# A change to a kernel

A Trainium2 kernel in raw Bass. Each change is traced through the code before it is run; then its result is given, and at the end why.

## The inputs

From the reference program:

~~~python
D_MODEL = 2048
BATCH = 1
SEQ = 256
DEPTH = 1
DEC_BATCH = 8
DEC_SEQ = 8
PAST_LEN = 2048
PAGE_SIZE = 128
MIX_WIDTH = D_MODEL
LRU_WIDTH = MIX_WIDTH // 2
LRU_HEADS = 8
LRU_BLOCK = LRU_WIDTH // LRU_HEADS
CONV_W = 4
LRU_C = 8.0
ATTN_WIDTH = MIX_WIDTH - LRU_WIDTH
HEAD_DIM = 128
N_HEADS = ATTN_WIDTH // HEAD_DIM
N_KV_HEADS = 2
GROUP = N_HEADS // N_KV_HEADS
WINDOW = 128
ROPE_THETA = 10000.0
D_FF = 5504
N_MOD = 9
EPS = 1e-6
NEG = -1e30
IN_SPLITS = (LRU_WIDTH, 2 * LRU_WIDTH, 2 * LRU_WIDTH + N_HEADS * HEAD_DIM,
             2 * LRU_WIDTH + (N_HEADS + N_KV_HEADS) * HEAD_DIM)
IN_COLS = 2 * LRU_WIDTH + (N_HEADS + 2 * N_KV_HEADS) * HEAD_DIM
kernel_name = 'hymba_rglru_swa_macaron_step'
_drawn_inputs = setup_inputs
def setup_inputs(seed: int = 0) -> dict:
    key = jax.random.key(seed)
    ks = iter(jax.random.split(key, 40))
    f32 = jnp.float32
    L = DEPTH
    def nrm(shape, scale):
        return jax.random.normal(next(ks), shape, f32) * scale
    u = jax.random.uniform(next(ks), (L, LRU_WIDTH), f32, 0.9, 0.999)
    return {
        'x_prompt': nrm((BATCH, SEQ, D_MODEL), 1.0),
        'x_sample': nrm((DEC_BATCH, DEC_SEQ, D_MODEL), 1.0),
        'c_prompt': nrm((BATCH, D_MODEL), 1.0),
        'c_sample': nrm((DEC_BATCH, D_MODEL), 1.0),
        'state_conv': nrm((L, DEC_BATCH, CONV_W - 1, LRU_WIDTH), 1.0),
        'state_lru': nrm((L, DEC_BATCH, LRU_WIDTH), 0.5),
        'cache_k_win': nrm((L, DEC_BATCH, WINDOW, N_KV_HEADS, HEAD_DIM), 1.0),
        'cache_v_win': nrm((L, DEC_BATCH, WINDOW, N_KV_HEADS, HEAD_DIM), 1.0),
        'ada_w': nrm((L, D_MODEL, N_MOD * D_MODEL), 0.5 * D_MODEL ** -0.5),
        'ada_b': nrm((L, N_MOD * D_MODEL), 0.02),
        'norm_ffn1': 1.0 + nrm((L, D_MODEL), 0.05),
        'norm_mix': 1.0 + nrm((L, D_MODEL), 0.05),
        'norm_ffn2': 1.0 + nrm((L, D_MODEL), 0.05),
        'ffn1_w_gate': nrm((L, D_MODEL, D_FF), D_MODEL ** -0.5),
        'ffn1_w_up': nrm((L, D_MODEL, D_FF), D_MODEL ** -0.5),
        'ffn1_w_down': nrm((L, D_FF, D_MODEL), D_FF ** -0.5),
        'w_in': nrm((L, D_MODEL, IN_COLS), D_MODEL ** -0.5),
        'conv_w': nrm((L, CONV_W, LRU_WIDTH), CONV_W ** -0.5),
        'conv_b': nrm((L, LRU_WIDTH), 0.02),
        'lru_w_a': nrm((L, LRU_HEADS, LRU_BLOCK, LRU_BLOCK), LRU_BLOCK ** -0.5),
        'lru_b_a': nrm((L, LRU_HEADS, LRU_BLOCK), 0.02),
        'lru_w_x': nrm((L, LRU_HEADS, LRU_BLOCK, LRU_BLOCK), LRU_BLOCK ** -0.5),
        'lru_b_x': nrm((L, LRU_HEADS, LRU_BLOCK), 0.02),
        'lru_lambda': jnp.log(u) - jnp.log1p(-u),
        'attn_sinks': nrm((L, N_HEADS), 1.0),
        'w_out': nrm((L, MIX_WIDTH, D_MODEL), MIX_WIDTH ** -0.5),
        'ffn2_w_gate': nrm((L, D_MODEL, D_FF), D_MODEL ** -0.5),
        'ffn2_w_up': nrm((L, D_MODEL, D_FF), D_MODEL ** -0.5),
        'ffn2_w_down': nrm((L, D_FF, D_MODEL), D_FF ** -0.5),
        'norm_final': 1.0 + nrm((D_MODEL,), 0.05),
    }
def setup_inputs(seed=0):
    import zlib
    import numpy as np
    out = dict(_drawn_inputs(seed))
    spreads = {}
    factors = {'norm_ffn1': 7.835, 'norm_ffn2': 7.506, 'lru_b_a': 8.0, 'lru_b_x': 8.0, 'attn_sinks': 8.0}
    for name, (base, spread) in spreads.items():
        noise = np.random.default_rng([zlib.crc32(name.encode()), seed]).standard_normal(out[name].shape)
        drawn = base * np.exp(spread * noise) if base else spread * noise
        out[name] = __import__('jax').numpy.asarray(drawn.astype(out[name].dtype))
    for name, factor in factors.items():
        out[name] = (out[name] * factor).astype(out[name].dtype)
    return out
~~~

## The kernel

This version passes the check below. Parts that the changes do not touch are left out, as marked.

~~~python
from contextlib import ExitStack
import concourse.bass as bass
from concourse import mybir
ALU = mybir.AluOpType
ACT = mybir.ActivationFunctionType
AX = mybir.AxisListType
F32 = mybir.dt.float32
F32R = mybir.dt.float32r
P = 128
D = 2048
KB = D // P
SEQ = 256
NB = 8
DS = 8
SAMP = NB * DS
T = SEQ + SAMP
NC_ = NB + 1
D_FF = 5504
FB = D_FF // P
CB = 8
# ... lines 21 to 29 left out
N_MOD = 9
# ... lines 31 to 39 left out
ACC = 4
TU = 2 * TAIL * P
QUARTERS = 4
PASSES, E = 8, 2
U_F1 = 0
G_F1 = 0
# ... lines 46 to 52 left out
G_MIX = G_C1 + (CHUNKS - 1) * CH_G + TAIL_G
# ... lines 54 to 88 left out
MIX_ORDER, MIX_KIND, MIX_GROUP, GATE_GROUP, MIX_FREED = mixer_plan()
# ... lines 90 to 104 left out
Y_ORDER, Y_BANK, Y_DONE = tail_plan()
# ... lines 106 to 120 left out
def build(nc, io):
    ctx = ExitStack()
    with ctx:
        def sb(name, shape, dt=F32):
            return ctx.enter_context(nc.sbuf_tensor(name, shape, dt))
        def sem(name):
            return ctx.enter_context(nc.semaphore(name))
# ... lines 128 to 132 left out
        with nc.sbuf_tensor("h_hi", [P, KB, T], F32R) as h_hi, nc.sbuf_tensor("h_lo", [P, KB, T], F32R) as h_lo:
            pass
        h_free = sb("h_free", [P, 2 * KB * T])
        mod = sb("mod", [P, N_MOD * KB, NC_])
# ... lines 137 to 141 left out
        with nc.sbuf_tensor("a_hi", [P, CB, T], F32R) as a_hi, nc.sbuf_tensor("a_lo", [P, CB, T], F32R) as a_lo:
# ... lines 143 to 154 left out
        at = 2 * CB * T
        silu_g, at = carve(at, 2, T)
        prod, at = carve(at, 2, T)
        xn, at = carve(at, 3, T)
        h_samp, at = carve(at, KB, SAMP)
        mod_row, at = carve(at, 256)
        rstd, at = carve(at, T)
        rms_t = rstd
        sum_sq, at = carve(at, T)
        diag, _ = carve(at, 3, P)
# ... lines 165 to 170 stand in the diff
        prm_tok, _ = carve(ffn_end, 5, P)
        y_tok, _ = carve(0, 3, D)
        mix, at = carve(0, KB, T)
        k_t, at = carve(at, NKV, T)
        swapped, at = carve(at, T)
        ck_t, at = carve(at, NB, P)
        q_p, at = carve(at, GRP, SEQ)
        q_s, at = carve(at, NB, GRP, DS)
        tok, at = carve(at, 5, NKV, P)
        score, at = carve(at, 3 * P)
        probs_t, at = carve(at, 3 * P)
        rope_c, rope_s = score[:, 0:T], probs_t[:, 0:T]
        v_t, _ = carve(at, NKV, T)
        xb_p, at = carve(at, 3 + SEQ)
        xb_s, at = carve(at, NB, 3 + DS)
        xc2, at = carve(at, 2, T)
        yf, at = carve(at, T)
        gel, at = carve(at, T)
        th_r, at = carve(at, T)
        th_x, at = carve(at, T)
        root = th_r
        a_p, at = carve(at, SEQ)
        a_s, at = carve(at, NB, 1 + DS)
        u_p, at = carve(at, SEQ)
        u_s, at = carve(at, NB, 1 + DS)
        hs_p, at = carve(at, SEQ)
        hs_s, at = carve(at, NB, 1 + DS)
        st, at = carve(at, 288)
        at = early = max(at, ffn_end)
        tables, at = carve(at, 2 * 3 * P + 4 + 2 * T)
        ck_tok, at = carve(at, NB, P)
        cv_tok, at = carve(at, NB, P)
        w_a, at = carve(at, GRP, P)
        w_x, at = carve(at, GRP, P)
# ... lines 205 to 228 left out
        eps = small[:, 78:79]
        warm = small[:, 79:80]
# ... lines 231 to 244 left out
        dve_freed = sem("dve_freed")
        act_freed = sem("act_freed")
        c_in, prm_in, ident_in, tables_in = map(sem, ("c_in", "prm_in", "ident_in", "tables_in"))
        x_in = [sem(f"x_in{t}") for t in range(3)]
        ck_in, cv_in, gates_in, sinks_in = map(sem, ("ck_in", "cv_in", "gates_in", "sinks_in"))
        set_up = sem("set_up")
        prod_ready = sem("prod_ready")
        c_silu, c_turned, prm_turned, c_ready, prm_ready = map(sem, ("c_silu", "c_turned", "prm_turned", "c_ready", "prm_ready"))
# ... lines 253 to 259 stand in the diff
        mod_half = sem("mod_half")
        mod_done = sem("mod_done")
        x_done = sem("x_done")
        squared = sem("squared")
        summed = sem("summed")
        ms_ready, rms_ready, rstd_ready = sem("ms_ready"), sem("rms_ready"), sem("rstd_ready")
        samp_scaled = sem("samp_scaled")
        scale_ready = sem("scale_ready")
        xn_ready, h_hi_ready, h_ready = map(sem, ("xn_ready", "h_hi_ready", "h_ready"))
        samp_ready, samp_hi_ready, samp_lo_ready = map(sem, ("samp_ready", "samp_hi_ready", "samp_lo_ready"))
        silu_ready, a_hi_ready, a_ready = map(sem, ("silu_ready", "a_hi_ready", "a_ready"))
# ... lines 271 to 336 left out
        def _(sp):
# ... lines 338 to 465 left out
            for n, col in list(enumerate(MIX_ORDER))[4:]:
# ... lines 467 to 471 left out
                if n == 12:
# ... lines 473 to 475 left out
                    for b in range(NB):
                        rows = slice(b * DS, (b + 1) * DS)
                        sp.dma_start(io['v_sample'][0, b, WIN - DS:], tok[rows, 2]).then_inc(tok_stored, 16)
                        sp.dma_start(io['k_sample'][0, b, WIN - DS:], tok[rows, 4]).then_inc(tok_stored, 16)
# ... lines 480 to 490 left out
            sp.wait_ge(h_ready, 3 * KB)
# ... lines 492 to 495 left out
            for q in range(4):
                cols = slice(4 * q * P, 4 * (q + 1) * P)
                for t in Y_ORDER[q]:
                    who, count = Y_DONE[q, t]
                    if q == 3 and who == "A":
                        continue
                    sp.wait_ge(y_copied if who == "A" else y_copied_2, count)
# ... lines 503 to 508 left out
        def _(pe):
# ... lines 510 to 514 left out
            def free_bank(g, gturns, freed_before=0):
                if g - ACC - freed_before >= 0 or gturns is not None:
                    pe.wait_ge(dve_freed, plus(g - ACC + 1 - freed_before, gturns, ACC))
# ... lines 518 to 523 left out
            def mod_unit(part, group):
# ... lines 525 to 527 left out
                else:
                    pe.wait_ge(mod_landed[part], mod_count(group))
# ... lines 530 to 575 left out
            def sum_of_squares(n, group=None, between=None):
# ... lines 577 to 579 left out
                for part in range(ahead):
                    mod_unit(part, group)
                pe.wait_ge(squared, (n - 1) * KB + KB)
                mm(psum[:, B_NORM, 0:T], ones, sq[:, (KB - 1) % 2, :], start=False, stop=True).then_inc(ms_ready, 1)
                for part in range(ahead, MODS):
                    mod_unit(part, group)
                between()
                for part in range(MODS - 2):
                    mod_unit(part, group + 1)
                mod_turn(group)
                for part in range(MODS - 2, MODS):
                    mod_unit(part, group + 1)
# ... lines 592 to 610 left out
            for part in range(4, MODS):
                mod_unit(part, 0)
            pe.wait_ge(prm_ready, 1)
            mod_turn(0)
            warm_up(B_LAST, WARM_HEAD)
            def pass_unit(e, i):
                u = 4 * e + i
                g = G_F1 + 4 * u
                arrive(u, None)
                if u == 0:
                    pe.wait_ge(x_moved, X_MOVES)
                    order = [(j, m) for j in range(E) for m in range(4)]
                else:
                    order = [(j, m) for m in range(4) for j in range(E)]
                for n, (j, m) in enumerate(order):
                    k = E * e + j
                    if u == 0 or m == 0:
                        pe.wait_ge(h_ready, k + 1)
                    if j == 0 and m % 2 == 0:
                        free_bank(g + m + 1, None)
                    last = products(bank(g + m), u, j, 4 * P, m * P, h_hi[:, k, :], h_lo[:, k, :], j == 0, j == E - 1)
                    if (j, m) == (E - 1, 0) and i == 2 and e < PASSES - 1:
                        for part in range(MODS):
                            mod_unit(part, e + 1)
                    if (j, m) == (E - 1, 1):
                        last.then_inc(pair_done, 1)
                        if i == 2 and e < PASSES - 1:
                            mod_turn(e + 1)
                last.then_inc(unit_done, 1)
            for e in range(PASSES):
                for i in range(4):
                    pass_unit(e, i)
            def project(u, turns, g, gturns, h0, freed_before=0):
                out = bank(g)
                for half in range(2):
# ... lines 646 to 648 left out
                    for j in range(HB):
                        k = half * HB + j
                        pe.wait_ge(h_ready, h0 + k + 1)
                        last = products(out, u + half, j, P, 0, h_hi[:, k, :], h_lo[:, k, :], k == 0, k == KB - 1)
                    last.then_inc(unit_done, 1)
            def side_by_side(u, turns, out, h0):
                for half in range(2):
                    for w in range(2):
                        arrive(u + 2 * half + w, turns)
                    for j in range(HB):
                        k = half * HB + j
                        pe.wait_ge(h_ready, h0 + k + 1)
                        for w in range(2):
                            last = products(out[w], u + 2 * half + w, j, P, 0, h_hi[:, k, :], h_lo[:, k, :], k == 0, k == KB - 1)
                            if j == HB - 1:
                                last.then_inc(unit_done, 1)
            def four_blocks(u, out, h0, half_done=None):
# ... lines 666 to 670 left out
                for j in range(Q):
                    pe.wait_ge(h_ready, h0 + j + 1)
# ... lines 673 to 677 left out
                for q in range(1, QUARTERS):
                    for w in range(2):
# ... lines 680 to 686 left out
                        else:
                            for j in range(Q):
                                pe.wait_ge(h_ready, h0 + q * Q + j + 1)
# ... lines 690 to 692 left out
            def ffn(u0, g0, h0, a0, freed_before, with_mod):
# ... lines 694 to 705 left out
                def down_eight(u, turns, g, gturns, a_before, group):
# ... lines 707 to 709 left out
                    for n in range(8):
                        arrive(u, turns)
                        free_bank(g, gturns, freed_before)
                        for j in range(CB):
                            pe.wait_ge(a_ready, a_before + (j + 1))
# ... lines 715 to 728 left out
                def down_with_groups(u, g):
                    for n in range(KB):
# ... lines 731 to 736 left out
                        for j in range(CB):
                            pe.wait_ge(a_ready, j + 1)
# ... lines 739 to 742 left out
                def tail(u, g):
# ... lines 744 to 746 left out
                    for n in range(KB // 2):
# ... lines 748 to 750 left out
                        for j in range(TAIL):
                            pe.wait_ge(a_ready, a0 + 4 * CB + j + 1)
# ... lines 753 to 791 left out
            def mix_free_bank(n):
                g = MIX_GROUP[n]
                freed_sem, count = MIX_FREED[g - ACC - G_MIX] if g - ACC >= G_MIX else ("V", g - ACC + 1)
                pe.wait_ge(dve_freed if freed_sem == "V" else act_freed, count)
# ... lines 796 to 799 left out
            def token_major(kv):
                pe.wait_ge(rope_done, kv + 1)
                pe.wait_ge(dve_freed, MIX_FREED[2 + kv][1])
# ... lines 803 to 882 left out
            def gates(kv, h):
# ... lines 884 to 887 left out
                for k, w in enumerate((w_a, w_x)):
                    g = GATE_GROUP[head] + k
                    freed_sem, count = MIX_FREED[g - ACC - G_MIX]
                    pe.wait_ge(dve_freed if freed_sem == "V" else act_freed, count)
# ... lines 892 to 919 left out
            with pe.Fori(0, 4) as i:
                for half, blocks in ((0, (0, 1)), (0, (2, 3)), (1, (0, 1)), (1, (2,)), (1, (3,))):
# ... lines 922 to 926 left out
                    for j in range(HB):
                        n = half * HB + j
                        pe.wait_ge(h_ready, 2 * KB + n + 1)
# ... lines 930 to 941 left out
            def turn_y(q):
                for i, t in enumerate(Y_ORDER[q]):
# ... lines 944 to 950 left out
                    if n >= 7:
                        who, count = Y_DONE[(n - 7) // 3, Y_ORDER[(n - 7) // 3][(n - 7) % 3]]
                        pe.wait_ge(y_copied if who == "A" else y_copied_2, count)
# ... lines 954 to 972 left out
        def _(act):
            run = nc.scalar.activation
            chained = [0]
            def chain(instruction):
                chained[0] += 1
                instruction.then_inc(act_chain, 1)
                act.wait_ge(act_chain, chained[0])
            def split(u, turns=None):
                n = unit_floats(u)
                act.wait_ge(landed[u % RAW], plus(16 * (u // RAW + 1), turns, 16))
                run(hi_slot(u)[:, 0:n], raw_slot(u)[:, 0:n], ACT.Copy).then_inc(hi_done, 1)
            def finished(u, turns=None):
                act.wait_ge(unit_done, plus(u + 1, turns, RAW))
            def copy_mod():
                run(mod_row, psum[:, B_MOD, 0:256], ACT.Copy).then_inc(mod_row_ready, 1)
            act.dma_start(c_tok[0:1, :], io['c_prompt']).then_inc(c_in, 16)
            act.dma_start(c_tok[1:NC_, :], io['c_sample']).then_inc(c_in, 16)
            act.wait_ge(c_in, 32)
            run(c_tok[0:NC_, :], c_tok[0:NC_, :], ACT.Silu).then_inc(c_silu, 1)
            def square(m, n, ready, count):
                act.wait_ge(ready, count)
# ... lines 994 to 996 left out
            def root_table():
                run(warm, eps, ACT.Sqrt)
            def rms(n):
                act.wait_ge(ms_ready, n)
                run(rms_t, psum[:, B_NORM, 0:T], ACT.Sqrt, bias=eps, scale=1.0 / D).then_inc(rms_ready, 1)
            def modulate(n, sh, first, end, u=None):
                for k in range(first, end):
                    if u is not None and k in EARLY:
                        finished(u + EARLY.index(k))
                        split(u + EARLY.index(k) + SPLIT)
                    act.wait_ge(xn_ready, n * KB + k + 1)
                    run(h_hi[:, k, 0:SEQ], xn[:, k % 3, 0:SEQ], ACT.Identity,
                        bias=mod[:, KB * sh + k, 0:1]).then_inc(h_hi_ready, 1)
                    part = sample_part(n, k)
                    if part is not None:
                        number, end_k = part
                        act.wait_ge(samp_ready, number)
                        run(h_hi[:, k:end_k, SEQ:T], h_samp[:, k:end_k, :], ACT.Copy).then_inc(samp_hi_ready, 1)
            act.wait_ge(set_up, SET_UP)
            def copy_group(group):
                act.wait_ge(mod_used, group * MODS + MODS)
                copy_mod()
            scrap = (h_lo[:, 0:8, 0:256], h_lo[:, 8:KB, 0:256], h_hi[:, 8:KB, 0:256])
            for t in range(3):
                act.wait_ge(x_in[t], 16)
                if t == 2:
                    act.wait_ge(blank, 1)
                run(scrap[t], x_tok[:, t, :].rearrange("p (a n) -> p a n", n=256), ACT.Square,
                    accum_out=ms_tok[:, t:t + 1]).then_inc(first_squares, 1)
# ... lines 1026 to 1033 stand in the diff
                run(h_hi[:, k, 0:SEQ], x_first[:, k, :], ACT.Identity, scale=mod[:, KB + k, 0:1],
                    bias=mod[:, k, 0:1]).then_inc(h_hi_ready, 1)
                if k == 0:
                    act.wait_ge(samp_ready, 1)
                    run(h_hi[:, 0:E, SEQ:T], h_samp[:, 0:E, :], ACT.Copy).then_inc(samp_hi_ready, 1)
# ... lines 1039 to 1069 stand in the diff
                def up_pair(u, turns, g, group):
                    if group is not None:
                        copy_group(group)
                    for n in range(8):
                        finished(u, turns)
                        if n % 4 == 2:
                            silu(g + n // 4 * 2, n // 4)
                        split(u + SPLIT, turns)
                        u += 1
                def down_eight(u, turns, group):
                    if group is not None:
                        copy_group(group)
                    for n in range(8):
                        finished(u, turns)
# ... lines 1084 to 1092 left out
                def tail(u, g):
                    for s in range(TAIL):
                        for n in range(4):
                            finished(u)
# ... lines 1097 to 1101 left out
                    for n in range(KB // 2):
                        finished(u)
# ... lines 1104 to 1106 left out
                def last_down(u, group):
                    if group is not None:
                        copy_group(group)
                    for n in range(KB):
# ... lines 1111 to 1114 left out
                        if norm == 3:
                            run(x[:, n, :], x[:, n, :], ACT.Copy, scale=final_norm[:, n:n + 1]).then_inc(xg_ready, 1)
# ... lines 1117 to 1119 left out
                if with_mod:
                    for n in range(KB):
                        if n % 4 == 0:
                            copy_group(8 + n // 4)
                        if n == 6:
                            act.wait_ge(sp_ready, 1)
                            run(sp_e, sp_e, ACT.Exp, scale=-1.0).then_inc(sp_exp, 1)
# ... lines 1127 to 1159 left out
            def evacuate(n):
# ... lines 1161 to 1163 left out
                if kind in "kq":
# ... lines 1165 to 1168 left out
                    run(swapped[64:128, :], src[0:64, :], ACT.Copy).then_inc(swapped_ready, 1)
                if kind == "x":
# ... lines 1171 to 1173 left out
                    run(xb_s[:, :, 3:3 + DS], sample(src), ACT.Copy).then_inc(act_freed, 1)
# ... lines 1175 to 1179 left out
            def gate_tanhs(kv, h):
# ... lines 1181 to 1184 left out
                run(th_r, bank(GATE_GROUP[head]), ACT.Tanh, scale=0.5, bias=half_ba[:, head:head + 1]).then_inc(act_freed, 1)
                run(th_x, bank(GATE_GROUP[head] + 1), ACT.Tanh, scale=0.5, bias=half_bx[:, head:head + 1]).then_inc(act_freed, 1)
            def gate_functions(kv, h):
# ... lines 1188 to 1193 left out
                run(root, root, ACT.Sqrt, scale=-0.25).then_inc(gate_acts, 1)
            def gelu_tanh(head):
                act.wait_ge(gel_z, head + 1)
                run(gel, gel, ACT.Tanh, scale=GELU_C).then_inc(gel_t, 1)
            def copy_cached_keys(kv, half):
                act.wait_ge(ck_turned, 2 * kv + half + 1)
                run(ck_t[:, 4 * half:4 * half + 4, :], psum[:, B_PT, :].rearrange("p (b n) -> p b n", n=P),
                    ACT.Copy).then_inc(ck_ready, 1)
            def copy_probs(kv, t):
                act.wait_ge(pt_turned, 6 * kv + t + 1)
                if t < GRP:
                    run(probs_t, psum[:, B_PT, 0:3 * P], ACT.Copy).then_inc(pt_copied, 1)
                else:
                    run(probs_t[:, 0:P], psum[:, B_PT, 0:P], ACT.Copy)
                    run(probs_t[0:SAMP, P:2 * P], psum[0:SAMP, B_PT, P:2 * P], ACT.Copy).then_inc(pt_copied, 1)
            def copy_values(kv, t):
                act.wait_ge(o_ready, 6 * kv + t + 1)
                if t < GRP:
                    run(mix[:, LH + GRP * kv + t, 0:SEQ], psum[:, B_O, 0:SEQ], ACT.Copy).then_inc(o_copied, 1)
# ... lines 1213 to 1235 left out
            def operand(first, end):
                for k in range(first, end):
                    run(h_hi[:, k - LH, :], mix[:, k, :], ACT.Copy).then_inc(h_hi_ready, 1)
            def early_operand():
                act.wait_ge(lru_done, LH - 1)
                for k in range(LH - 1):
                    run(h_hi[:, LH + k, :], mix[:, k, :], ACT.Copy).then_inc(early_hi, 1)
# ... lines 1243 to 1291 left out
            run(h_hi[:, KB - 1, :], mix[:, LH - 1, :], ACT.Copy).then_inc(h_hi_ready, LH)
# ... lines 1293 to 1316 left out
            run(st_rows[0:32, 2 * P:3 * P], psum[0:32, B_PT, 2 * P:3 * P], ACT.Copy).then_inc(st_copied, 1)
# ... lines 1318 to 1320 left out
            for t in range(3):
                rows = P if t < 2 else SAMP
                last = run(rstd_tok[0:rows, t:t + 1], psum[0:rows, B_LAST, t:t + 1], ACT.Sqrt, bias=ms_tok[0:rows, t:t + 1],
                           scale=1.0 / D)
            last.then_inc(tok_rms, 1)
            act.wait_ge(tok_rstd, 1)
            for q in range(4):
                for i, t in enumerate(Y_ORDER[q]):
                    if Y_DONE[q, t][0] == "A":
                        act.wait_ge(y_turned, 3 * q + i + 1)
                        rows = P if t < 2 else SAMP
                        run(y_tok[0:rows, t, 4 * q * P:4 * (q + 1) * P], psum[0:rows, Y_BANK[q, t], :], ACT.Copy,
                            scale=rstd_tok[0:rows, t:t + 1]).then_inc(y_copied, 1)
# ... lines 1334 to 1337 left out
        def _(dve):
            v = nc.vector
            chained = [0]
            def chain(instruction):
                chained[0] += 1
                instruction.then_inc(dve_chain, 1)
                dve.wait_ge(dve_chain, chained[0])
            def split(u, turns=None):
                n = unit_floats(u)
                dve.wait_ge(hi_done, plus(u + 1, turns, RAW))
                v.tensor_tensor(lo_slot(u)[:, 0:n], raw_slot(u)[:, 0:n], hi_slot(u)[:, 0:n],
                                ALU.subtract).then_inc(lo_done, 1)
            def finished(u, turns=None):
                dve.wait_ge(unit_done, plus(u + 1, turns, RAW))
# ... lines 1352 to 1355 left out
            def add_pairs(group):
                blk = slice(E * group, E * (group + 1))
                at = mod[:, 0:2 * KB, :].rearrange("p (h k) n -> p h k n", h=2)[:, :, blk, :]
                bias = prm[:, C_ADAB:C_ADAB + 2 * KB].rearrange("p (h k) -> p h k", h=2)[:, :, blk]
                add_sums(group, at, bias)
            def add_sums(group, at, bias):
# ... lines 1362 to 1364 left out
                v.tensor_tensor(at, src[:, 0], bias, ALU.add).then_inc(mod_half, 1)
                dve.wait_ge(mod_half, group + 1)
                v.tensor_tensor(at, at, src[:, 1], ALU.add).then_inc(mod_done, 1)
            v.memset(x_tok[SAMP:P, 2, :], 0.0).then_inc(blank, 1)
            v.memset(c_t[:, :, NC_:32], 0.0)
            def copy_c():
                dve.wait_ge(c_turned, 1)
                src = psum[:, 5, 0:NC_ * KB].rearrange("p (k c) -> p k c", c=NC_)
                v.tensor_copy(c_t[:, :, 0:NC_], src).then_inc(c_ready, 1)
            def scale(n, vector, k0, blocks, groups):
                at = mod[:, KB * vector + k0:KB * vector + k0 + blocks, :]
                w = prm[:, C_NORM + KB * n + k0:C_NORM + KB * n + k0 + blocks].unsqueeze(2).broadcast_to((P, blocks, NC_))
                dve.wait_ge(mod_done, groups)
                v.scalar_tensor_tensor(out=at, in0=at, scalar=1.0, in1=w, op0=ALU.add, op1=ALU.mult).then_inc(scale_ready, 1)
            def normed(n, sc, k):
                dve.wait_ge(rstd_ready, n + 1)
                dve.wait_ge(scale_ready, k // E + 1 if n == 0 else PASSES + n)
                if k >= 3:
                    dve.wait_ge(h_ready, H_BASE[n] + k - 2)
                v.scalar_tensor_tensor(out=xn[:, k % 3, 0:SEQ], in0=x[:, k, 0:SEQ], scalar=mod[:, KB * sc + k, 0:1],
                                       in1=rstd[:, 0:SEQ], op0=ALU.mult, op1=ALU.mult).then_inc(xn_ready, 1)
            def lo_part(n, sh, k):
                part = sample_part(n, k)
                if part is not None:
                    number, end_k = part
                    dve.wait_ge(samp_hi_ready, number)
                    v.tensor_tensor(h_lo[:, k:end_k, SEQ:T], h_samp[:, k:end_k, :], h_hi[:, k:end_k, SEQ:T],
                                    ALU.subtract).then_inc(samp_lo_ready, 1)
                    dve.wait_ge(samp_lo_ready, number)
                dve.wait_ge(h_hi_ready, H_BASE[n] + k + 1)
                v.scalar_tensor_tensor(out=h_lo[:, k, 0:SEQ], in0=xn[:, k % 3, 0:SEQ], scalar=mod[:, KB * sh + k, 0:1],
                                       in1=h_hi[:, k, 0:SEQ], op0=ALU.add, op1=ALU.subtract).then_inc(h_ready, 1)
            def samples(n, sh, k):
# ... lines 1398 to 1403 left out
                v.tensor_tensor(out, out, mod[:, KB * sh + k:KB * sh + end_k, 1:NC_].unsqueeze(3).broadcast_to((P, blocks, NB, DS)),
                                ALU.add).then_inc(samp_ready, 1)
# ... lines 1406 to 1408 left out
            def modulate(n, sc, sh, first, end, u=None):
                if n:
                    reciprocal(n)
                for k in range(first, end + 2):
                    if u is not None and k - 1 in EARLY:
                        finished(u + EARLY.index(k - 1))
                        split(u + EARLY.index(k - 1) + SPLIT)
                    if n and k - 2 >= first:
                        lo_part(n, sh, k - 2)
                        if k == 2:
                            samples(n, sh, 1)
                    if k < end:
                        normed(n, sc, k)
                        if n and k % Q == 0:
                            samples(n, sh, k)
                    if n == 0 and k - 2 >= first:
                        lo_part(n, sh, k - 2)
# ... lines 1426 to 1431 left out
            def lru_constants():
# ... lines 1433 to 1437 left out
                chain(v.reciprocal(sp_q, sp_q))
                chain(v.tensor_tensor(sp_e, sp_e, sp_q, ALU.mult))
                chain(v.tensor_tensor(sp_s, sp_e, sp_e, ALU.mult))
                chain(v.tensor_scalar(sp_q, sp_s, 1.0 / 15, None, ALU.mult))
                for odd in (13, 11, 9, 7, 5, 3):
                    chain(v.scalar_tensor_tensor(out=sp_q, in0=sp_q, scalar=1.0 / odd, in1=sp_s, op0=ALU.add, op1=ALU.mult))
                chain(v.scalar_tensor_tensor(out=sp_q, in0=sp_q, scalar=1.0, in1=sp_e, op0=ALU.add, op1=ALU.mult))
                chain(v.tensor_scalar(sp_s, lam, -1.0, 0.0, ALU.mult, ALU.max))
                chain(v.scalar_tensor_tensor(out=sp_s, in0=sp_q, scalar=2.0, in1=sp_s, op0=ALU.mult, op1=ALU.add))
# ... lines 1447 to 1467 left out
                v.tensor_scalar(diag[:, t, :], ident[:, :], rstd_tok[:, t:t + 1], None, ALU.mult).then_inc(diag_ready, 1)
            dve.wait_ge(root_spread, 1)
            v.tensor_copy(rstd, psum[:, 5, 0:T]).then_inc(rstd_ready, 1)
            dve.wait_ge(rstd_ready, 1)
            dve.wait_ge(x_moved, X_MOVES)
            v.tensor_tensor(h_samp[:, 0:E, :], x[:, 0:E, SEQ:T], rstd[:, SEQ:T].unsqueeze(1).broadcast_to((P, E, SAMP)),
                            ALU.mult).then_inc(first_scaled, 1)
# ... lines 1475 to 1500 stand in the diff
                u = 4 * e + i
                g = G_F1 + 4 * u + 2 * pair
                src = psum[:, g % ACC:g % ACC + 2, 0:T]
                blk = slice(i // 2 * 4 + 2 * pair, i // 2 * 4 + 2 * pair + 2)
                sums = part[:, i % 2, blk, :]
                if pair == 0:
                    dve.wait_ge(pair_done, u + 1)
                else:
                    finished(u)
                if e == 0:
                    v.tensor_copy(sums, src).then_inc(dve_freed, 2)
# ... lines 1512 to 1552 stand in the diff
                src = bank(g)
                v.scalar_tensor_tensor(out=xm[:, 0:SEQ], in0=src[:, 0:SEQ], scalar=gate[:, 0:1], in1=xm[:, 0:SEQ],
                                       op0=ALU.mult, op1=ALU.add)
                v.tensor_tensor(sample(prod[:, g % 2, :]), sample(src), gate[:, 1:NC_].unsqueeze(2).broadcast_to((P, NB, DS)),
                                ALU.mult).then_inc(dve_freed, 1)
                dve.wait_ge(dve_freed, before + 1)
                v.tensor_tensor(xm[:, SEQ:T], xm[:, SEQ:T], prod[:, g % 2, SEQ:T], ALU.add).then_inc(x_done, 1)
            def ffn(u0, g0, a0, vector, freed_before, with_mod):
                def hidden(step, g, gturns, block_of, count):
                    dve.wait_ge(silu_ready, count + 1)
                    v.scalar_tensor_tensor(out=prod[:, step % 2, :], in0=silu_g[:, step % 2, :], scalar=0.5,
                                           in1=bank(g + 1), op0=ALU.mult, op1=ALU.mult).then_inc(dve_freed, 2)
                    dve.wait_ge(dve_freed, plus(g + 2 - freed_before, gturns, ACC))
                    dst_hi = a_hi[:, bass.ds(block_of, 1), :].rearrange("p a n -> p (a n)")
                    dst_lo = a_lo[:, bass.ds(block_of, 1), :].rearrange("p a n -> p (a n)")
                    v.tensor_copy(dst_hi, prod[:, step % 2, :]).then_inc(a_hi_ready, 1)
                    dve.wait_ge(a_hi_ready, count + 1)
                    v.tensor_tensor(dst_lo, prod[:, step % 2, :], dst_hi, ALU.subtract).then_inc(a_ready, 1)
                def up_pair(u, turns, g, gturns, first_block, count, group):
                    for n in range(8):
                        finished(u, turns)
                        if n % 4 == 2:
                            finished(u + 1, turns)
                            hidden(n // 4, g, gturns, first_block + n // 4, count + n // 4)
# ... lines 1577 to 1581 left out
                def down_eight(u, turns, g, gturns, m, group, last=None):
                    for n in range(8):
                        finished(u, turns)
# ... lines 1585 to 1664 left out
            def evacuate(n):
                kind, kv, h = MIX_KIND[n]
                src = bank(MIX_GROUP[n])
                if kind == "v":
                    v.tensor_copy(v_t[:, kv, :], src).then_inc(dve_freed, 1)
                if kind in "kq":
# ... lines 1671 to 1673 left out
                    v.tensor_tensor(rope_s, swapped, sin, ALU.mult).then_inc(dve_freed, 1)
                    dve.wait_ge(dve_freed, MIX_FREED[MIX_GROUP[n] - G_MIX][1])
                    if kind == "k":
                        v.tensor_tensor(k_t[:, kv, :], rope_c, rope_s, ALU.add).then_inc(rope_done, 1)
                    else:
                        v.tensor_tensor(q_p[:, h, :], rope_c[:, 0:SEQ], rope_s[:, 0:SEQ], ALU.add)
                        v.tensor_tensor(q_s[:, :, h, :], sample(rope_c), sample(rope_s), ALU.add).then_inc(rope_done, 1)
# ... lines 1681 to 1736 left out
            def softmax_head(kv, t):
# ... lines 1738 to 1740 left out
                v.scalar_tensor_tensor(out=score[:, 0:n], in0=psum[:, B_SCORE, 0:n], scalar=SCALE, in1=mask,
                                       op0=ALU.mult, op1=ALU.add).then_inc(masked, 1)
# ... lines 1743 to 1783 left out
            def operand(first, end):
                for k in range(first, end):
                    if k < LH - 1:
                        dve.wait_ge(early_hi, k + 1)
                    else:
                        dve.wait_ge(h_hi_ready, 2 * KB + (k + LH) % KB + 1)
                    slot = (k + LH) % KB
                    v.tensor_tensor(h_lo[:, slot, :], mix[:, k, :], h_hi[:, slot, :], ALU.subtract).then_inc(h_ready, 1)
# ... lines 1792 to 1843 left out
            v.tensor_scalar(ms_tok[:, 0:2], psum[:, B_NORM, 0:2], 1.0 / D, EPS, ALU.mult, ALU.add).then_inc(tok_part, 1)
            v.tensor_scalar(ms_tok[0:SAMP, 2:3], psum[0:SAMP, B_NORM, 2:3], 1.0 / D, EPS, ALU.mult, ALU.add).then_inc(tok_part, 1)
# ... lines 1846 to 1857 left out
        def _(pool):
            g = nc.gpsimd
            chained = [0]
            def chain(instruction):
                chained[0] += 1
                instruction.then_inc(pool_chain, 1)
                pool.wait_ge(pool_chain, chained[0])
            g.memset(ones, 1.0).then_inc(set_up, 1)
            g.memset(eps, EPS).then_inc(set_up, 1)
# ... lines 1867 to 1891 left out
            def load_gates(kv):
                heads = slice(GRP * kv, GRP * (kv + 1))
                pool.dma_start(w_a, io['lru_w_a'][0, heads].rearrange("h i j -> i h j")).then_inc(gates_in, 16)
                pool.dma_start(w_x, io['lru_w_x'][0, heads].rearrange("h i j -> i h j")).then_inc(gates_in, 16)
            def add_squares(n, end, sc=None):
                for m in range(end):
# ... lines 1898 to 1902 left out
                    else:
                        pool.wait_ge(summed, SUMMED[n] + m)
                        g.tensor_tensor(sum_sq, sum_sq, sq[:, m % 2, :], ALU.add).then_inc(summed, 1)
                    if sc is not None and m % Q == Q - 1:
                        scaled_samples(sc, m // Q).then_inc(samp_scaled, 1)
            def vec(at, k):
                return mod[:, KB * at + k:KB * at + k + Q, 1:NC_].unsqueeze(3).broadcast_to((P, Q, NB, DS))
            def scaled_samples(sc, q):
                k = q * Q
                out = h_samp[:, k:k + Q, :].rearrange("p k (b s) -> p k b s", s=DS)
                return g.tensor_tensor(out, x[:, k:k + Q, SEQ:T].rearrange("p k (b s) -> p k b s", s=DS), vec(sc, k), ALU.mult)
            def scale_samples():
                pool.wait_ge(rstd_ready, 1)
                pool.wait_ge(first_scaled, 2)
                g.tensor_tensor(h_samp[:, E:KB, :], x[:, E:KB, SEQ:T],
# ... lines 1918 to 1924 stand in the diff
                    vectors = [mod[:, KB * at + k:KB * at + k + E, 1:NC_].unsqueeze(3).broadcast_to((P, E, NB, DS))
                               for at in (sc, sh)]
                    chain(g.tensor_tensor(out, out, vectors[0], ALU.mult))
                    g.tensor_tensor(out, out, vectors[1], ALU.add).then_inc(samp_ready, 1)
            def squares_and_samples(n, sc):
                pool.wait_ge(scale_ready, PASSES + n)
                add_squares(n, KB - 1, sc)
                pool.wait_ge(squared, (n - 1) * KB + KB)
# ... lines 1933 to 1938 stand in the diff
            pool.wait_ge(mod_used, 16 * MODS)
            load_cached_keys(0)
            pool.wait_ge(mod_used, 18 * MODS)
            load_cached_values(0)
            pool.wait_ge(mod_used, 20 * MODS)
            load_gates(0)
            for n, (new, old) in enumerate((('k_sample', 'cache_k_win'), ('v_sample', 'cache_v_win'))):
                pool.wait_ge(mod_used, (22 + 2 * n) * MODS)
                pool.dma_start(io[new][0, :, 0:WIN - DS].rearrange("b s h d -> b (s h d)"),
                               io[old][0, :, DS:WIN].rearrange("b s h d -> b (s h d)")).then_inc(cache_stored, 16)
            squares_and_samples(1, 4)
            conv_state = prm[:, C_SCONV:C_SCONV + NB * 3 * LH].rearrange("p (b j k) -> p b j k", j=3, k=LH)
# ... lines 1951 to 1960 left out
            def save_state(head):
                pool.wait_ge(lru_done, head + 1)
                g.tensor_copy(new_lru_s[:, :, head], hs_s[:, :, DS])
                g.tensor_copy(new_lru_p[:, head:head + 1], hs_p[:, SEQ - 1:SEQ]).then_inc(state_saved, 1)
            for head in range(LH):
# ... lines 1966 to 1970 left out
                chain(g.tensor_scalar(gel, gel, 0.044715, 1.0, ALU.mult, ALU.add))
                g.tensor_tensor(gel, gel, yf, ALU.mult).then_inc(gel_z, 1)
                pool.wait_ge(gel_t, head + 1)
                chain(g.tensor_scalar(gel, gel, 1.0, None, ALU.add))
# ... lines 1975 to 2029 left out
~~~

## The check

Each version is built for the chip and then run in the instruction-level simulator with its race detector on. The run must end, and the outputs must be finite and agree with the reference within bounds. A version can fail by a data race, a semaphore race, a deadlock, NaN or inf, wrong values, a read of memory that it has not written, or a refusal by the build. The simulator fills memory that was never written with NaN and refuses most reads of bytes that still belong to an earlier tile.

## Change 1, to the kernel above

~~~diff
--- before.py
+++ after.py
@@ -165,6 +165,7 @@
         sq, at = carve(at, 2, T)
         mod_raw_2, ffn_end = carve(at, MODS // 2, UNIT)
         part, _ = carve(0, 2, CB, T)
+        prods = (prod, xn[:, 0:2, :], silu_g, prod)
         x_tok, _ = carve(0, 3, D)
         x_first, _ = carve(2 * CB * T, E, SEQ)
         c_tok, _ = carve(3 * D, D)
@@ -253,7 +254,7 @@
         x_turned, x_moved = sem("x_turned"), sem("x_moved")
         first_squares, first_rms, first_root, diag_ready, root_spread = map(
             sem, ("first_squares", "first_rms", "first_root", "diag_ready", "root_spread"))
-        all_scaled, pair_done = sem("all_scaled"), sem("pair_done")
+        all_scaled, pair_done, pool_prod = sem("all_scaled"), sem("pair_done"), sem("pool_prod")
         blank, first_scaled = sem("blank"), sem("first_scaled")
         mod_row_ready = sem("mod_row_ready")
         mod_turned = sem("mod_turned")
@@ -1026,8 +1027,8 @@
             root_table()
             act.wait_ge(first_squares, 3)
             run(rstd_tok, ms_tok, ACT.Sqrt, bias=eps, scale=1.0 / D).then_inc(first_rms, 1)
+            copy_group(0)
             split(0)
-            copy_group(0)
             act.wait_ge(scale_ready, 1)
             act.wait_ge(first_scaled, 2)
             for k in range(E):
@@ -1039,31 +1040,47 @@
             for u in range(1, 3):
                 split(u)
             def silu_pair(n):
-                if n:
-                    act.wait_ge(prod_ready, n)
                 act.wait_ge(dve_freed, G_F1 + 4 * (4 * (PASSES - 1) + n // 2 * 2) + 2 * (n % 2) + 2)
-                run(silu_g, part[:, 0, 2 * n:2 * n + 2, :], ACT.Silu).then_inc(silu_ready, 2)
-            for e in range(PASSES):
-                u, last = 4 * e, e == PASSES - 1
-                if last:
-                    silu_pair(0)
-                    silu_pair(1)
+                blk = part[:, 0, 2 * n:2 * n + 2, :]
+                run(blk, blk, ACT.Silu).then_inc(silu_ready, 2)
+            def round_pair(n, ready, count):
+                act.wait_ge(ready, count)
+                run(a_hi[:, 2 * n:2 * n + 2, :], prods[n], ACT.Copy, scale=0.5).then_inc(a_hi_ready, 2)
+            for e in range(PASSES - 1):
+                u = 4 * e
                 if e:
                     finished(u - 1)
                 split(u + 3)
-                finished(u)
-                split(u + 4)
-                if last:
-                    silu_pair(2)
-                else:
-                    copy_group(e + 1)
-                    modulate(0, 0, (e + 1) * E, (e + 2) * E)
+                if e:
+                    finished(u)
+                    split(u + 4)
+                copy_group(e + 1)
+                modulate(0, 0, (e + 1) * E, (e + 2) * E)
+                if e == 0:
+                    finished(u)
+                    split(u + 4)
                 finished(u + 1)
                 split(u + 5)
-                if last:
-                    silu_pair(3)
                 finished(u + 2)
                 split(u + 6)
+            u = 4 * (PASSES - 1)
+            run(warm, eps, ACT.Silu)
+            silu_pair(0)
+            silu_pair(1)
+            finished(u - 1)
+            split(u + 3)
+            finished(u)
+            split(u + 4)
+            round_pair(0, pool_prod, 1)
+            silu_pair(2)
+            round_pair(1, pool_prod, 2)
+            silu_pair(3)
+            finished(u + 1)
+            split(u + 5)
+            round_pair(2, prod_ready, 1)
+            round_pair(3, prod_ready, 2)
+            finished(u + 2)
+            split(u + 6)
             def ffn(u0, g0, x0, norm, with_mod):
                 def silu(g, step):
                     run(silu_g[:, step % 2, :], bank(g), ACT.Silu).then_inc(silu_ready, 1)
@@ -1475,26 +1492,24 @@
             v.tensor_tensor(x_first, x[:, 0:E, 0:SEQ], rstd[:, 0:SEQ].unsqueeze(1).broadcast_to((P, E, SEQ)),
                             ALU.mult).then_inc(first_scaled, 1)
             parameters()
-            split(0)
             add_pairs(0)
             scale(0, 1, 0, E, 1)
             dve.wait_ge(first_scaled, 2)
             dve.wait_ge(scale_ready, 1)
-            out = h_samp[:, 0:E, :].rearrange("p k (b s) -> p k b s", s=DS)
-            vec = [mod[:, KB * at:KB * at + E, 1:NC_].unsqueeze(3).broadcast_to((P, E, NB, DS)) for at in (1, 0)]
-            chain(v.tensor_tensor(out, out, vec[0], ALU.mult))
-            v.tensor_tensor(out, out, vec[1], ALU.add).then_inc(samp_ready, 1)
+            split(0)
             for k in range(E):
                 v.tensor_scalar(xn[:, k % 3, 0:SEQ], x_first[:, k, :], mod[:, KB + k, 0:1], mod[:, k, 0:1], ALU.mult,
                                 ALU.add).then_inc(xn_ready, 1)
+                dve.wait_ge(xn_ready, k + 1)
+                dve.wait_ge(h_hi_ready, k + 1)
                 if k == 0:
+                    v.tensor_tensor(h_lo[:, k, 0:SEQ], xn[:, k % 3, 0:SEQ], h_hi[:, k, 0:SEQ], ALU.subtract)
                     dve.wait_ge(samp_hi_ready, 1)
                     v.tensor_tensor(h_lo[:, 0:E, SEQ:T], h_samp[:, 0:E, :], h_hi[:, 0:E, SEQ:T],
-                                    ALU.subtract).then_inc(samp_lo_ready, 1)
-                    dve.wait_ge(samp_lo_ready, 1)
-                dve.wait_ge(xn_ready, k + 1)
-                dve.wait_ge(h_hi_ready, k + 1)
-                v.tensor_tensor(h_lo[:, k, 0:SEQ], xn[:, k % 3, 0:SEQ], h_hi[:, k, 0:SEQ], ALU.subtract).then_inc(h_ready, 1)
+                                    ALU.subtract).then_inc(h_ready, 1)
+                else:
+                    v.tensor_tensor(h_lo[:, k, 0:SEQ], xn[:, k % 3, 0:SEQ], h_hi[:, k, 0:SEQ],
+                                    ALU.subtract).then_inc(h_ready, 1)
             for u in range(1, 3):
                 split(u)
             def take_pair(e, i, pair):
@@ -1512,41 +1527,56 @@
                 else:
                     dve.wait_ge(dve_freed, g - 2 * CB + 2)
                     v.tensor_tensor(sums, src, sums, ALU.add).then_inc(dve_freed, 2)
-                if e == PASSES - 1 and i % 2 == 1:
-                    n = i // 2 * 2 + pair
-                    dve.wait_ge(dve_freed, g + 2)
-                    dve.wait_ge(silu_ready, 2 * n + 2)
-                    v.scalar_tensor_tensor(out=prod, in0=silu_g, scalar=0.5, in1=sums,
-                                           op0=ALU.mult, op1=ALU.mult).then_inc(prod_ready, 1)
-                    dve.wait_ge(prod_ready, n + 1)
-                    v.tensor_copy(a_hi[:, blk, :], prod).then_inc(a_hi_ready, 2)
-                    dve.wait_ge(a_hi_ready, 2 * n + 2)
-                    v.tensor_tensor(a_lo[:, blk, :], prod, a_hi[:, blk, :], ALU.subtract).then_inc(a_ready, 2)
-            for e in range(PASSES):
-                u, last = 4 * e, e == PASSES - 1
+            def multiply_pair(n):
+                blk = slice(2 * n, 2 * n + 2)
+                dve.wait_ge(silu_ready, 2 * n + 2)
+                dve.wait_ge(dve_freed, G_F1 + 4 * (4 * (PASSES - 1) + 3) + 2 * (n % 2) + 2)
+                v.tensor_tensor(prods[n], part[:, 0, blk, :], part[:, 1, blk, :], ALU.mult).then_inc(prod_ready, 1)
+            def rest_of_pair(n):
+                blk = slice(2 * n, 2 * n + 2)
+                dve.wait_ge(a_hi_ready, 2 * n + 2)
+                v.scalar_tensor_tensor(out=a_lo[:, blk, :], in0=prods[n], scalar=0.5, in1=a_hi[:, blk, :],
+                                       op0=ALU.mult, op1=ALU.subtract).then_inc(a_ready, 2)
+            for e in range(PASSES - 1):
+                u, k = 4 * e, (e + 1) * E
                 for i in range(2):
                     take_pair(e, i, 0)
                     take_pair(e, i, 1)
                 split(u + 3)
-                split(u + 4)
+                if e:
+                    split(u + 4)
                 take_pair(e, 2, 0)
-                if not last:
-                    k = (e + 1) * E
-                    add_pairs(e + 1)
-                    scale(0, 1, k, E, e + 2)
-                    for n in range(E):
-                        normed(0, 1, k + n)
+                add_pairs(e + 1)
+                scale(0, 1, k, E, e + 2)
+                for n in range(E):
+                    normed(0, 1, k + n)
                 take_pair(e, 2, 1)
-                if not last:
-                    for n in range(E):
-                        lo_part(0, 0, k + n)
+                for n in range(E):
+                    lo_part(0, 0, k + n)
+                if e == 0:
+                    split(u + 4)
                 take_pair(e, 3, 0)
-                if not last:
-                    split(u + 5)
+                split(u + 5)
                 take_pair(e, 3, 1)
-                if last:
-                    split(u + 5)
                 split(u + 6)
+            e = PASSES - 1
+            for i in range(2):
+                take_pair(e, i, 0)
+                take_pair(e, i, 1)
+            split(4 * e + 3)
+            take_pair(e, 2, 0)
+            split(4 * e + 4)
+            take_pair(e, 2, 1)
+            rest_of_pair(0)
+            take_pair(e, 3, 0)
+            multiply_pair(2)
+            rest_of_pair(1)
+            take_pair(e, 3, 1)
+            multiply_pair(3)
+            rest_of_pair(2)
+            split(4 * e + 5)
+            rest_of_pair(3)
+            split(4 * e + 6)
             def update(m, g, vector, before):
                 gate = mod[:, bass.ds(m + KB * vector, 1), :].rearrange("p a c -> p (a c)")
                 xm = x[:, bass.ds(m, 1), :].rearrange("p a n -> p (a n)")
@@ -1918,7 +1948,7 @@
                                 rstd[:, SEQ:T].unsqueeze(1).broadcast_to((P, KB - E, SAMP)), ALU.mult).then_inc(all_scaled, 1)
                 pool.wait_ge(all_scaled, 1)
             def samples(sc, sh):
-                for e in range(1, PASSES):
+                for e in range(PASSES):
                     pool.wait_ge(scale_ready, e + 1)
                     k = e * E
                     out = h_samp[:, k:k + E, :].rearrange("p k (b s) -> p k b s", s=DS)
@@ -1933,6 +1963,11 @@
                 scaled_samples(sc, Q - 1).then_inc(samp_scaled, 1)
             scale_samples()
             samples(1, 0)
+            for n in range(2):
+                pool.wait_ge(silu_ready, 2 * n + 2)
+                pool.wait_ge(dve_freed, G_F1 + 4 * (4 * (PASSES - 1) + 1) + 2 * n + 2)
+                g.tensor_tensor(prods[n], part[:, 0, 2 * n:2 * n + 2, :], part[:, 1, 2 * n:2 * n + 2, :],
+                                ALU.mult).then_inc(pool_prod, 1)
             pool.wait_ge(mod_used, 14 * MODS)
             pool.dma_start(sinks, io['attn_sinks'].broadcast_to((P, NH))).then_inc(sinks_in, 16)
             pool.dma_start(tables, io['tables']).then_inc(tables_in, 16)
~~~

### Trace

1. The hunks in order.
- Carve: `prods` names `prod`, `xn[:, 0:2, :]`, `silu_g` and `prod` again, each [P, 2, 320].
- Semaphores: `pool_prod` is added.
- ACT start: `copy_group(0)` moves ahead of `split(0)`.
- ACT passes: the SiLU now runs in place on `part[:, 0]`. `round_pair` writes `a_hi` at scale 0.5. The last pass is unrolled, and for e = 0 `split(u + 4)` moves behind `modulate`.
- DVE first group: `split(0)` moves behind `scale`, and the two `h_samp` multiply/add instructions go. In the k = 0 branch the sample subtraction now increments `h_ready`, where it incremented `samp_lo_ready`, and the wait on `samp_lo_ready` goes.
- DVE passes: `take_pair` loses its tail, `multiply_pair` and `rest_of_pair` appear, and the last pass is unrolled.
- Pool: `samples` starts at e = 0, and two multiplies feed `pool_prod`.

2. Addresses. `part` is floats 0 to 5120 (2·8·320). `silu_g` is 5120 to 5760, `prod` 5760 to 6400, `xn` 6400 to 7360 and `h_samp` 7360 to 8384. `a_hi` and `a_lo` are two [P, 8, 320] buffers, and the carve starts `silu_g` at `2 * CB * T`. So `part[:, 0]` is taken to be `a_hi` and `part[:, 1]` to be `a_lo`; the base itself is in left-out lines. `x_first` is 5120 to 5632, inside `silu_g`.

3. ACT start. Can `copy_group(0)` first make a cycle? It waits for `mod_used` 8, which PE mod units give. Those wait for `mod_landed`, not for a weight split. DVE reaches `add_pairs(0)` without `hi_done`, then runs `split(0)`, which needs ACT's `split(0)` just after `copy_group(0)`. No loop appears in the printed lines.

4. Samples of group 0 on Pool. `scale_samples` waits for `first_scaled` 2, so DVE's write of `h_samp[:, 0:E]` has landed. `pool.wait_ge(scale_ready, e + 1)` with e = 0 needs 1, and `scale` itself waited for `mod_done` 1, which covers both halves of `mod` in `add_pairs(0)`. The multiply is chained before the add, and the add takes `samp_ready` to 1. ACT's `act.wait_ge(samp_ready, 1)` reads after that. All eight increments for norm 0 now come from Pool, in order: e = 0 gives 1, e = 1 gives 2, e = 7 gives 8.

5. DVE loop `for k in range(E)`, E = 2. At k = 0, `xn_ready` and `h_hi_ready` reach 1 and the prompt part of `h_lo` is subtracted without an increment. Then `samp_hi_ready` 1 is awaited and the sample subtraction gives `h_ready` 1. At k = 1, `h_ready` is 2. Does the uncounted first subtraction reach PE in time? The Trainium skill states that VectorE's queue is strict FIFO and that a next op that is held does not start until the pipe empties. It also says that this drain is not a data-visibility fence. If it failed, it would be a race at PE's first read; step 6 is followed on its own.

6. The semaphore dropped there. The old sample subtraction carried `.then_inc(samp_lo_ready, 1)`. Which waits relied on that count? `lo_part` does:
`dve.wait_ge(samp_hi_ready, number)`, then a subtraction with `.then_inc(samp_lo_ready, 1)`, then `dve.wait_ge(samp_lo_ready, number)`.
`lo_part` is unchanged, and so is `sample_part`, since no hunk touches it. Its body is left out, but `number` can be recovered. ACT's `modulate` uses the same pair: `act.wait_ge(samp_ready, number)` before reading `h_samp[:, k:end_k, :]`. In the kernel that passes, `samp_ready` 1 came from DVE for blocks 0 and 1, and 2 from Pool for blocks 2 and 3. A `number` of 1 at k = 2 would let ACT read blocks 2 and 3 while Pool is still writing them. So `number` is 2 at k = 2, and 8 at k = 14.

7. First trip by hand, e = 0, k = (e + 1)·E = 2. DVE runs four `take_pair` calls, `split(3)`, `take_pair(0, 2, 0)`, `add_pairs(1)`, `scale`, `normed(0, 1, 2)`, `normed(0, 1, 3)` and `take_pair(0, 2, 1)`. Then comes `lo_part(0, 0, 2)`. `samp_hi_ready` reaches 2: one from the k = 0 branch on ACT, one from `modulate`. The subtraction raises `samp_lo_ready` from 0 to 1, and DVE then waits for 2. Before the change the count stood at 1 beforehand and the wait passed at 2.

8. Can anything else supply the missing count? The printed increments of `samp_lo_ready` are the one in `lo_part` and the removed one. The next increment stands behind the blocked wait on the same queue. A left-out line that also incremented it would be old code, and no hunk adds a replacement. DVE therefore stops with `h_ready` at 2. PE's `pass_unit(1, 0)` has u = 4 and E·e + j = 2, so it waits for `h_ready` 3, which only `lo_part` gives, after the blocked wait. `pair_done` and `unit_done` stop there, and ACT and Pool stall behind them. This holds on every schedule.

9. Last pass, briefly. `silu_pair(0)` to `silu_pair(3)` wait for `dve_freed` 114, 116, 122 and 124, the last gate sums of each pair. Pool waits for 118 and 120, and `multiply_pair` for 126 and 128, the matching up sums. Each count is g + 2 of the right `take_pair`.

10. Reuse of buffers. Pool's write of `xn[:, 0:2, :]` follows `dve_freed` 120, issued after `lo_part` of k = 15, and `silu_ready` 4, issued after ACT's last `modulate`. `multiply_pair(3)` rewrites `prod` after `rest_of_pair(0)`, which waited for `a_hi_ready` 2, so ACT's read of `prod` is over. `a_hi` is written only after `pool_prod` or `prod_ready`, so the reads of `part` precede it. GpSimd sees SBUF operands only. No second fault appears here.

11. Weighing. The certain fault is the lost `samp_lo_ready` increment: the unchanged wait in `lo_part` asks for a count that is one short, in the first pass, on DVE itself. The uncounted subtraction in step 5 is a weaker, only possible concern. The forecast is that the run hangs with DVE waiting for `samp_lo_ready` 2 and PE for `h_ready` 3.

Verdict before the run: it deadlocks (chance of passing: 4 in 100).

### Result

The version deadlocked.

~~~text
DeadlockException: Deadlock detected!
simulate(): machine quiescent with 17 timeline(s) still parked — deadlock:
  core 0 I-11908: parked on SemWait { wait: SyncWait { sync_type: semaphore, id: 117, ant_name: Some("unit_done"), wait_mode: sem_ge_imm, wait_value: Some(5), wait_reg: None }, receive_overhead_ns: 4 }
  core 0 I-133: parked on SemWait { wait: SyncWait { sync_type: semaphore, id: 116, ant_name: Some("lo_done"), wait_mode: sem_ge_imm, wait_value: Some(5), wait_reg: None }, receive_overhead_ns: 0 }
  core 0 I-13894: parked on SemWait { wait: SyncWait { sync_type: semaphore, id: 167, ant_name: Some("samp_lo_ready"), wait_mode: sem_ge_imm, wait_value: Some(2), wait_reg: None }, receive_overhead_ns: 11 }
  core 0 I-17955: parked on SemWait { wait: SyncWait { sync_type: semaphore, id: 161, ant_name: Some("scale_ready"), wait_mode: sem_ge_imm, wait_value: Some(3), wait_reg: None }, receive_overhead_ns: 35 }
[cut]
~~~

## Trying a fix

Step 6 found it: DVE is parked on `samp_lo_ready` 2, one short, and Pool's `scale_ready` 3 stands behind it. The parked `lo_done` 5 is likely the sync engine's; the count stays short since `split(4)` follows `lo_part`. The message is cut. The uncounted prompt subtraction can supply the increment.

~~~diff
--- before.py
+++ after.py
@@ -1504,6 +1504,8 @@
                 dve.wait_ge(h_hi_ready, k + 1)
                 if k == 0:
-                    v.tensor_tensor(h_lo[:, k, 0:SEQ], xn[:, k % 3, 0:SEQ], h_hi[:, k, 0:SEQ], ALU.subtract)
+                    v.tensor_tensor(h_lo[:, k, 0:SEQ], xn[:, k % 3, 0:SEQ], h_hi[:, k, 0:SEQ],
+                                    ALU.subtract).then_inc(samp_lo_ready, 1)
                     dve.wait_ge(samp_hi_ready, 1)
+                    dve.wait_ge(samp_lo_ready, 1)
                     v.tensor_tensor(h_lo[:, 0:E, SEQ:T], h_samp[:, 0:E, :], h_hi[:, 0:E, SEQ:T],
                                     ALU.subtract).then_inc(h_ready, 1)
~~~

`samp_lo_ready` stands at 1 before the passes, so `lo_part` at k = 2 reaches 2 and later trips match again. The new wait also puts the prompt subtraction before `h_ready` 1. The producer precedes its wait on DVE, so no cycle arises. The remaining risk is a second fault in the last pass, which never ran; its printed counts and buffer reuse agree. Chance of passing: 85 in 100.

The patched version passed the check.

The pass confirms that the missing count held DVE and that the last pass, which the failing run never reached, completes; the patched version was not run on a chip. The patch cures the fault: the prompt subtraction supplies the count. It gives up the uncounted issue, since the sample subtraction now also waits for the prompt one. The run did not test that wait apart from the increment. Whose wait is at `lo_done` 5 stays a guess, as said.

## Why change 1 failed

The rule comes from the code: a wait above the reachable count never passes, and an increment that stands behind the wait on the same queue cannot help it. In the earlier kernel the same `lo_part` was protected by the first group's sample subtraction, whose increment started the count that the unchanged helper continues. A chip would hang too (not run).

The trace in hindsight. The forecast of a hang was right. Steps 6 to 8 decided it: the lost increment, `number` recovered as 2, and 1 against 2 at k = 2.

Guesses: step 3's "`mod_used` 8" needs `MODS`, which is left out. Steps 8 and 11 put PE at "`h_ready` 3", but `arrive(u, None)` comes first and its body is left out; the printed part of the message shows `lo_done` 5 and no `h_ready` wait, so PE's parking place stays unsettled. Step 8 is wrong that Pool stalls behind `pair_done` and `unit_done`: Pool is parked on `scale_ready` 3, which DVE's own `scale` in the e = 1 trip gives, behind the blocked wait. Step 2's base is also left out, as it says.

The message confirms `number` 2. In the patched version step 5's uncounted subtraction increments `samp_lo_ready` and is waited for before `h_ready` 1. Steps 9 and 10 concern a last pass that the failing run never reached; their counts recompute correctly, and the patched version ran that pass and passed.

To carry over. When a change removes a semaphore increment or moves it to another semaphore, recount every unchanged wait on the old one, including waits with absolute counts in shared helpers that run later.
